# Hymba block with short convolution, chunked state-space mixing and gated feed-forward network

A Trainium2 kernel in Tile, and a series of changes to it. Each change is traced through the code, then its result is given.

The kernel normalises and transposes the tokens, projects them with weights split into a high and a low F32R part, and sends projected rows through convolutions or a gate on ScalarE and VectorE to DRAM scratch. A chunked state-space scan, gated rows and an output projection then give the hidden state that is stored in `d_h`. The feed-forward part splits its input into four quarters `b11`, `b12`, `b21`, `b22` in `xr`, and forms each 2 by 2 block product from seven products on the operands `B1`, `T1` to `T4` and `B22`. `first(q)` runs the two products on the two pairs of `B1` and `rest(q)` the other five for each of 11 values of `q`, with partial sums in four PSUM slots of tag `pr`. Pools that close hand their bytes to pools opened later, and the scheduler derives the waits from the reads and writes that each tile receives in code order.

## The inputs

The reference program's inputs, by name, type and shape:

~~~text
x_prompt: float32 [1, 1024, 1024]
x_sample: float32 [8, 8, 1024]
state_sconv: float32 [1, 8, 2, 512]
state_ssm_conv: float32 [1, 8, 3, 1536]
state_ssm: float32 [1, 8, 2, 8, 64, 128]
meta_tokens: float32 [16, 1024]
norm_mix_pre: float32 [1, 1024]
norm_mix_post: float32 [1, 1024]
w_in: float32 [1, 1024, 4112]
sconv_w: float32 [1, 3, 512]
sconv_norm: float32 [1, 512]
ssm_conv_w: float32 [1, 4, 1536]
ssm_conv_b: float32 [1, 1536]
dt_bias: float32 [1, 16]
A_log: float32 [1, 16]
D_skip: float32 [1, 16]
ssm_norm: float32 [1, 1024]
w_out: float32 [1, 1536, 1024]
norm_ffn_pre: float32 [1, 1024]
norm_ffn_post: float32 [1, 1024]
w_gate: float32 [1, 1024, 2816]
w_up: float32 [1, 1024, 2816]
w_down: float32 [1, 2816, 1024]
~~~

## The kernel

This version passes the check below. Parts that the changes do not touch are left out, as marked.

~~~python
from contextlib import ExitStack
import concourse.bass as bass
import concourse.tile as tile
from concourse import mybir
from concourse.masks import make_identity
from concourse._compat import with_exitstack
F32 = mybir.dt.float32
F32R = mybir.dt.float32r
BF16 = mybir.dt.bfloat16
AF = mybir.ActivationFunctionType
ALU = mybir.AluOpType
PSUM = bass.MemoryType.PSUM
DRAM = bass.MemoryType.DRAM
P = 128
DM = 1024
KD = DM // P
NMETA = 16
SEQ = 1024
NCH = SEQ // P
NS = 8
LS = 8
TS0 = NMETA + SEQ
T = TS0 + NS * LS
H = 16
DFF = 2816
NF = DFF // P
EPS = 1e-6
CUTS = [(0, 272), (272, 384), (656, 448)]
NT = 448
TT = [(0, NMETA)] + [(NMETA + P * i, P) for i in range(NCH)] + [(TS0, NS * LS)]
O_GB, O_GC, O_HV, O_Z, O_X, O_DT = 0, 512, 1024, 1536, 2560, 4096
ROW = 1152
HPF = 500
NACC = 2
FM1 = range(8)
FM2 = range(10)
GM = range(4)
YB = 1
SAMP = {1: (0,), 2: (1,), 3: (2, 3), 4: (4, 5), 5: (6,), 6: (7,)}
LATE = (9,)
WIDE = True
SORD = "c0 c1 v0 v1 b0 c2 b1 v2 c3 b2 v3 b3"
RES = [1, 2, 3]
FNS = [5, 6, 7]
CONVS = 6
NSM = 2
HP1, HP2, HP3 = 2000, 200, 500
GROUPS = ((1, 2, 3), (4, 9, 5), (6, 7, 8))
ND = 3
HP4, HP5, HPW = 300, 1000, 300
FILL = [2, 2, 2, 3, 2, 2, 2, 2, 3]
FIN = {4: (1,), 5: (2, 3, 4), 6: (5,), 7: (6,), 8: (7,), 9: (8,)}
@with_exitstack
def hymba_kernel(ctx, tc, x_prompt, x_sample, state_sconv, state_ssm_conv, state_ssm, meta_tokens,
# ... lines 55 to 59 left out
    V, S, G, PE, SY = nc.vector, nc.scalar, nc.gpsimd, nc.tensor, nc.sync
# ... lines 61 to 63 left out
    def x_rows(i):
        if i == 0:
            return meta_tokens
        if i <= NCH:
            return xp[P * (i - 1):P * i, :]
        return xs_in
    def y_rows(i):
        return yp[P * (i - 1):P * i, :] if i <= NCH else ys_out
    cp = ctx.enter_context(tc.tile_pool(name="cp", bufs=1))
    tp = ctx.enter_context(tc.tile_pool(name="tp", bufs=2))
    wpx = tc.tile_pool(name="wp", bufs=1)
    wp = wpx.__enter__()
    dp = ctx.enter_context(tc.tile_pool(name="dp", bufs=1, space=DRAM))
    d_xbc = dp.tile([12, P, T], F32, name="d_xbc")
    d_z = dp.tile([8, P, T], F32, name="d_z")
    d_ya = dp.tile([4, P, T], F32, name="d_ya")
    d_yb = {i: dp.tile([8, P, w], F32, name=f"d_yb{i}") for i, (_, w) in enumerate(TT)}
    d_y = {i: dp.tile([8, P, w], F32, name=f"d_y{i}") for i, (_, w) in enumerate(TT)}
    d_h = {i: dp.tile([w, DM], F32, name=f"d_h{i}") for i, (_, w) in enumerate(TT)}
    d_a = dp.tile([H, NCH + 1, P], F32, name="d_a")
    d_a2 = {n: dp.tile([P, NF // 2, 512], F32, name=f"d_a{n}") for n in (1, 2, 6, 7, 5, 4, 3)}
    d_fs = dp.tile([NF, 2, P, 32], F32, name="d_fs")
    d_t = dp.tile([P, 4, NF // 2, 512], F32, name="d_t")
    lo_turn = [0]
    def minus(out, a, hi, eng=None):
        if eng is None:
            lo_turn[0] += 1
            eng = G if lo_turn[0] % 2 == 0 else V
        eng.tensor_tensor(out=out, in0=a, in1=hi.bitcast(F32), op=ALU.subtract)
    def split_w(src, kk, m, dst=None, eng=None):
        raw = wp.tile([P, kk * m], F32, tag="raw", name="raw", bufs=3)
        SY.dma_start(raw[:, :].rearrange("p (k m) -> p k m", m=m), src)
        if dst is None:
            dst = [wp.tile([P, kk * m], F32R, tag="w" + x, name="w" + x, bufs=2) for x in ("hi", "lo")]
        hi, lo = dst
        S.activation(hi[:, :], raw[:, :], AF.Copy)
        minus(lo[:, :], raw[:, :], hi[:, :], eng)
        return hi, lo
    ident = cp.tile([P, P], F32, name="ident")
    make_identity(nc, ident)
    ones = cp.tile([P, P], F32, name="ones")
    V.memset(ones, 1.0)
    U = cp.tile([P, P], F32, name="U")
    G.affine_select(out=U, in_=ones, compare_op=ALU.is_ge, fill=0.0, base=0,
                    pattern=[[1, P]], channel_multiplier=-1)
    bd8 = cp.tile([P, 64], F32, name="bd8")
# ... lines 110 to 115 left out
    Us = cp.tile([64, 64], F32, name="Us")
    V.tensor_tensor(out=Us, in0=bd8[0:64], in1=U[0:64, 0:64], op=ALU.mult)
    bd64 = cp.tile([P, P], F32, name="bd64")
# ... lines 119 to 121 left out
    I2 = cp.tile([32, H], F32, name="I2")
    V.tensor_tensor(out=I2, in0=ident[0:32, 0:16], in1=ident[0:32, 16:32], op=ALU.add)
    eps_c = cp.tile([P, 1], F32, name="eps_c")
    V.memset(eps_c, EPS)
    mhalf = cp.tile([P, 1], F32, name="mhalf")
    V.memset(mhalf, -0.5)
    def rstd_of(ss, w, d, name):
        v = tp.tile([P, 1], F32, tag="rv", name=name, bufs=4)
        V.tensor_scalar(out=v[:w], in0=ss[:w], scalar1=1.0 / d, scalar2=EPS, op0=ALU.mult, op1=ALU.add)
        r = tp.tile([P, 1], F32, tag="rr", name=name + "r", bufs=4)
        G.tensor_tensor(out=r[:w], in0=v[:w], in1=mhalf[:w], op=ALU.pow)
        return r
    def square_sum(pool, src, w, name):
        junk = pool.tile([P, DM], BF16, tag="junk", name=name + "j", bufs=1)
        ss = tp.tile([P, 1], F32, tag="ss", name=name, bufs=6)
        S.activation(junk[:w, :], src, AF.Square, accum_out=ss[:w])
        return ss
    prow = tc.tile_pool(name="prow", bufs=1, side="right")
    pr = prow.__enter__()
    pearly = tc.tile_pool(name="pearly", bufs=1, side="right")
    pe = pearly.__enter__()
    px = tc.tile_pool(name="px", bufs=1, side="right")
    pxo = px.__enter__()
    xprep = tc.tile_pool(name="xprep", bufs=1)
    xq = xprep.__enter__()
    psx = tc.tile_pool(name="psA", bufs=2, space=PSUM, reuse_waits="tile")
    ps = psx.__enter__()
    xts = {}
    MS = NMETA + NS * LS
    def load_x(i):
        xts[i] = xq.tile([P, DM], F32, tag="tok", name=f"xt{i}", bufs=8)
        if i == 0:
            SY.dma_start(xts[i][:NMETA, :], meta_tokens)
            SY.dma_start(xts[i][NMETA:MS, :], xs_in)
        else:
            SY.dma_start(xts[i], x_rows(i))
    load_x(1)
    pre_bc = xq.tile([P, DM], F32, name="pre_bc")
# ... lines 160 to 162 left out
    xh = [pxo.tile([P, KD, n], F32R, name=f"xh{t}") for t, (_, n) in enumerate(CUTS)]
    xl = [pxo.tile([P, KD, n], F32R, name=f"xl{t}") for t, (_, n) in enumerate(CUTS)]
    def row_tile(name):
        return pr.tile([P, ROW], F32, tag="row", name=name, bufs=5)
    def weights(c0, eng=None):
        return split_w(w_in[:, c0:c0 + P].rearrange("(k p) m -> p k m", p=P), KD, P, eng=eng)
    def big(name):
        return ps.tile([P, DM], F32, tag="big", name=name)
    turn = [0, None]
    def bank(name):
        q = turn[0] % 6
        turn[0] += 1
        if q < 2:
            return ps.tile([P, 512], F32, tag="acc", name=name, bufs=NACC)
        if q % 2 == 0:
            turn[1] = big(name)
        return turn[1][:, (q % 2) * 512:(q % 2) * 512 + 512]
    def project_tile(w_, t, name, wide=False, skip=0):
# ... lines 181 to 184 left out
        acc = bank(f"{name}_{t}") if wide else ps.tile([P, 512], F32, tag="acc", name=f"{name}_{t}", bufs=NACC)
# ... lines 186 to 193 left out
    def project(c0, name, skip=0):
        w_ = weights(c0)
        for t in range(3):
            yield (t,) + project_tile(w_, t, name, skip=skip)
    def parts(t, pad):
        a, n = CUTS[t]
        b = a + n
        out = [(slice(0, min(b, TS0) - a), slice(pad + a, pad + min(b, TS0)))]
        if b > TS0:
            out.append((slice(TS0 - a, n), None))
        return out
    def sample_rows(row, pad):
        return row[:, pad + TS0:pad + TS0 + NS * (pad + LS)].rearrange("p (b i) -> p b i", i=pad + LS)
    def b_i(ap):
        return ap.rearrange("p (b i) -> p b i", i=LS)
    def conv(acc, row, pad, wcol, bcol, wv):
        smp = sample_rows(row, pad)
        for dst, src in ((acc[:, 0:TS0], lambda i: row[:, i:i + TS0]),
                         (b_i(acc[:, TS0:T]), lambda i: smp[:, :, i:i + LS])):
            S.activation(dst, src(pad), AF.Identity, scale=wv[:, wcol(pad):wcol(pad) + 1],
                         bias=0.0 if bcol is None else wv[:, bcol:bcol + 1])
            for i in range(pad):
                V.scalar_tensor_tensor(out=dst, in0=src(i), scalar=wv[:, wcol(i):wcol(i) + 1], in1=dst,
                                       op0=ALU.mult, op1=ALU.add)
    def dt_tile(t):
        c0, n = CUTS[t]
        acc = ps.tile([P, 512], F32, tag="acc", name=f"dt_{t}", bufs=NACC)[:2 * H, :n]
        sl = slice(c0, c0 + n)
        for k in range(KD):
            PE.matmul(acc, wd[:, k, :], xh[t][:, k, :], start=k == 0, stop=False)
            PE.matmul(acc, wd[:, k, :], xl[t][:, k, :], start=False, stop=k == KD - 1)
        V.tensor_copy(dtT[:2 * H, sl], acc)
    def xbc_begin(j, eng=None):
        return j, row_tile(f"xr{j}"), weights(O_X + j * P, eng)
    def xbc_history(st):
        j, row, _ = st
        G.memset(row[:, 0:3], 0.0)
        G.tensor_copy(sample_rows(row, 3)[:, :, 0:3], xhist[:, j, :].rearrange("p (b i) -> p b i", i=3))
    def xbc_tile(st, t, wide=False):
        j, row, w_ = st
        smp = sample_rows(row, 3)
        _, pt = project_tile(w_, t, f"px{j}", wide)
        for pc, rc in parts(t, 3):
            if rc is not None:
                S.activation(row[:, rc], pt[:, pc], AF.Copy)
            else:
                S.activation(smp[:, :, 3:3 + LS], b_i(pt[:, pc]), AF.Copy)
    def xbc_end(st):
        j, row, _ = st
        smp = sample_rows(row, 3)
        acc = row_tile(f"xa{j}")
        G.tensor_copy(xlast[:, j, 0:24].rearrange("p (b i) -> p b i", i=3), smp[:, :, LS:LS + 3])
        G.tensor_copy(xlast[:, j, 24:27], row[:, TS0:TS0 + 3])
        conv(acc, row, 3, lambda i: i * 12 + j, 48 + j, vec)
        S.activation(acc[:, 0:T], acc[:, 0:T], AF.Silu)
        SY.dma_start(d_xbc[j], acc[:, 0:T])
    def norm_x(i):
        xt, w = xts[i], P if i else MS
        r = rstd_of(square_sum(xq, xt[:w, :], w, f"xs{i}"), w, DM, f"xr{i}")
        V.scalar_tensor_tensor(out=xt[:w, :], in0=xt[:w, :], scalar=r[:w], in1=pre_bc[:w, :],
                               op0=ALU.mult, op1=ALU.mult)
    def split_x(i):
        xt, w = xts[i], P if i else MS
        pt = ps.tile([P, KD, P], F32, tag="big", name=f"xT{i}")
        for k in range(KD):
            PE.transpose(pt[:, k, :w], xt[:w, k * P:(k + 1) * P], ident[:w, :w])
        for t0, c0, n in ((TT[i][0], 0, P),) if i else ((0, 0, NMETA), (TS0, NMETA, NS * LS)):
            t = max(q for q in range(3) if CUTS[q][0] <= t0)
            sl = slice(t0 - CUTS[t][0], t0 - CUTS[t][0] + n)
            dh, dl = xh[t][:, :, sl], xl[t][:, :, sl]
            S.activation(dh, pt[:, :, c0:c0 + n], AF.Copy)
            V.tensor_tensor(out=dl, in0=pt[:, :, c0:c0 + n], in1=dh.bitcast(F32), op=ALU.subtract)
    xlast = pe.tile([P, 12, 27], F32, tag="xlast", name="xlast")
    slast = pe.tile([P, 4, 18], F32, tag="slast", name="slast")
    xhist = pe.tile([P, 12, 24], F32, tag="xhist", name="xhist")
    shist = pe.tile([P, 4, 16], F32, tag="shist", name="shist")
    dtT = row_tile("dtT")
    first = []
    norm_x(1)
    norm_x(2)
# ... lines 274 to 276 left out
    wdr = xq.tile([P, KD, H], F32, tag="wdr", name="wdr")
    SY.dma_start(wdr, w_in[:, O_DT:O_DT + H].rearrange("(k p) m -> p k m", p=P))
    wd = xq.tile([P, KD, 2 * H], F32R, tag="wd", name="wd")
    S.activation(wd[:, :, 0:H], wdr, AF.Copy)
    V.tensor_tensor(out=wd[:, :, H:2 * H], in0=wdr, in1=wd[:, :, 0:H].bitcast(F32), op=ALU.subtract)
    split_x(0)
    first.append(xbc_begin(8, G))
    load_x(3)
    norm_x(3)
    first.append(xbc_begin(9, G))
# ... lines 287 to 296 left out
    for hist, flat, r, j0, n in ((xhist, xflat, 24, 0, 6), (xhist, xflat, 24, 6, 6), (shist, sflat, 16, 0, 4)):
        st = row_tile(f"hist{r}{j0}")
        SY.dma_start(st[:r, :n * P], flat[:, j0 * P:(j0 + n) * P])
        pth = ps.tile([P, n, r], F32, tag="small", name=f"pth{r}{j0}", bufs=NSM)
# ... lines 301 to 303 left out
    NV = 84
    vr = xq.tile([NV, P], F32, name="vr")
# ... lines 306 to 310 left out
    hb = cp.tile([P, 3 * H], F32, name="hb")
    for i, v in enumerate((dt_bias, A_log, D_skip)):
        SY.dma_start(hb[:, i * H:(i + 1) * H], v[0].partition_broadcast(P))
    Dp = cp.tile([P, 8], F32, name="Dp")
# ... lines 315 to 317 left out
    Aneg = cp.tile([P, H], F32, name="Aneg")
    S.activation(Aneg, hb[:, H:2 * H], AF.Exp)
    V.tensor_scalar(out=Aneg, in0=Aneg, scalar1=-1.0, scalar2=None, op0=ALU.mult)
    vec = cp.tile([P, NV], F32, name="vec")
    ptv = ps.tile([P, NV], F32, tag="small", name="ptv", bufs=NSM)
# ... lines 323 to 325 left out
    for t in range(3):
# ... lines 327 to 330 left out
        dt_tile(t)
        for st in first:
            xbc_tile(st, t)
    for st, j in zip(first, (8, 9)):
        xbc_history(st)
    xprep.__exit__(None, None, None)
    pfx = tc.tile_pool(name="pf", bufs=1, reuse_waits="tile")
    pf = pfx.__enter__()
    p1 = tc.tile_pool(name="p1", bufs=1, reuse_waits="tile")
    po = p1.__enter__()
    for st in first:
        xbc_end(st)
    def m_tile(name):
        return po.tile([P, 8, P], F32, tag="M", name=name, bufs=3)
    NC2 = NCH + 2
    pd = ps.tile([P, NC2, H], F32, tag="small", name="pd", bufs=NSM)
    for i, (t0, w) in enumerate(TT):
        PE.matmul(pd[:w, i, :], dtT[:2 * H, t0:t0 + w], I2, start=True, stop=True)
    def sc(name):
        return po.tile([P, NC2, H], F32, tag="sc_" + name, name=name)
    dt, a_tok, a_end = sc("dt"), sc("a_tok"), sc("a_end")
    tmp = m_tile("dtmp")[:, :, :].rearrange("p j t -> p (j t)")
    t1, t2, t3, da = (tmp[:, q * NC2 * H:(q + 1) * NC2 * H].rearrange("p (c h) -> p c h", h=H) for q in range(4))
    wdt = po.tile([NMETA, 1, H], F32, tag="wdt", name="wdt")
    V.memset(dt, 0.0)
    def valid(ap):
        return [ap[:, 1:1 + NCH, :], ap[:NMETA, 0:1, :], ap[:NS * LS, NCH + 1:NC2, :]]
    for d, s_, b in zip(valid(dt), valid(pd), (P, NMETA, NS * LS)):
        V.tensor_tensor(out=d, in0=s_, in1=hb[:b, 0:H].unsqueeze(1).to_broadcast([b, d.shape[1], H]), op=ALU.add)
    V.tensor_scalar(out=t1, in0=dt, scalar1=0.0, scalar2=None, op0=ALU.max)
    V.scalar_tensor_tensor(out=t2, in0=t1, scalar=2.0, in1=dt, op0=ALU.mult, op1=ALU.subtract)
    S.activation(t2, t2, AF.Exp, scale=-1.0)
    V.tensor_scalar(out=t3, in0=t2, scalar1=2.0, scalar2=None, op0=ALU.add)
    V.reciprocal(t3, t3)
    V.tensor_tensor(out=t2, in0=t2, in1=t3, op=ALU.mult)
    V.tensor_tensor(out=t3, in0=t2, in1=t2, op=ALU.mult)
    V.tensor_scalar(out=dt, in0=t3, scalar1=1.0 / 17.0, scalar2=None, op0=ALU.mult)
    for k in range(7, 0, -1):
        V.scalar_tensor_tensor(out=dt, in0=dt, scalar=1.0 / (2 * k + 1), in1=t3, op0=ALU.add, op1=ALU.mult)
    V.scalar_tensor_tensor(out=dt, in0=dt, scalar=1.0, in1=t2, op0=ALU.add, op1=ALU.mult)
    V.scalar_tensor_tensor(out=dt, in0=dt, scalar=2.0, in1=t1, op0=ALU.mult, op1=ALU.add)
    V.tensor_tensor(out=da, in0=dt, in1=Aneg[:, :].unsqueeze(1).to_broadcast([P, NC2, H]), op=ALU.mult)
    for dst, lhs in ((a_tok, (U, U[0:NMETA, 0:NMETA], Us)), (a_end, (ones, ones[0:NMETA, 0:NMETA], bd8[0:64]))):
        pc = ps.tile([P, NC2, H], F32, tag="small", name="pc", bufs=NSM)
        for o, l, r_, d in zip(valid(pc), lhs, valid(da), valid(dst)):
            PE.matmul(o.rearrange("p c h -> p (c h)"), l, r_.rearrange("p c h -> p (c h)"), start=True, stop=True)
            V.tensor_copy(d, o)
    cdec = po.tile([P, NCH, H], F32, tag="cdec", name="cdec")
# ... lines 379 to 385 left out
    aTs = po.tile([H, NS * LS], F32, tag="soe", name="aTs")
    for c0, n in ((0, 4), (4, 4), (8, 1)):
        pa = ps.tile([P, 4, P], F32, tag="small", name=f"pa{c0}", bufs=NSM)
# ... lines 389 to 403 left out
    def load_xb(i):
        t0, w = TT[i]
        xb = po.tile([P, 12, P], F32, tag="xb", name=f"xb{i}", bufs=2)
        SY.dma_start(xb[:, :, :w], d_xbc[:, :, t0:t0 + w].rearrange("j p t -> p j t"))
        return xb
    def tokens(xb, i, want_dt):
# ... lines 410 to 413 left out
        pb = ps.tile([P, 2 * P], F32, tag="small", name=f"pb{i}", bufs=NSM)
        for g in range(2):
            PE.transpose(pb[:w, g * P:(g + 1) * P], xb[:, 8 + g, :w], ident)
        bt = po.tile([P, 2 * P], F32, tag="btS" if i > NCH else "bt", name=f"bt{i}")
        S.activation(bt[:w], pb[:w], AF.Copy)
        out = [bt]
        for wgt, nm in ((dt, "xd"), (wdt, "xw")):
            o = po.tile([P, DM], F32, tag=nm, name=f"{nm}{i}")
# ... lines 422 to 430 left out
    def y_of(i, xb, bt, xd, off):
# ... lines 432 to 434 left out
        if smp:
            E = po.tile([P, 8, NS * LS], F32, tag="ES", name="ES")
            y = po.tile([P, 8, NS * LS], F32, tag="yS", name="yS")
        else:
            E = po.tile([P, 8, P], F32, tag="E", name=f"E{i}")
            y = po.tile([P, 8, P], F32, tag="y", name=f"y{i}", bufs=YB)
# ... lines 441 to 444 left out
        pcb = ps.tile([P, 2, P], F32, tag="small", name=f"pcb{i}", bufs=NSM)
        cb = po.tile([P, 2, P], F32, tag="cb", name=f"cb{i}")
# ... lines 447 to 452 left out
        for g in range(2):
            M = m_tile(f"M{i}{g}")
# ... lines 455 to 464 left out
            V.tensor_tensor(out=mg, in0=mg, in1=cb[:w, g, :w].unsqueeze(1).to_broadcast([w, 8, w]), op=ALU.mult)
            Ms.append(M)
        if not smp:
            po_ = big(f"po{i}")
            pov = po_.rearrange("p (j t) -> p j t", j=8)
            off(pov)
        for j in range(8):
            S.activation(y[:, j, :w], xb[:, j, :w], AF.Copy, scale=Dp[:, j:j + 1])
        if not smp:
            V.tensor_tensor(out=E, in0=pov, in1=E, op=ALU.mult)
        pd_ = big(f"pd{i}")
# ... lines 476 to 480 left out
        if not smp:
            G.tensor_tensor(out=y, in0=y, in1=E, op=ALU.add)
# ... lines 483 to 486 left out
    def finish(i):
        t0, w = TT[i]
        y = pf.tile([P, 8, P], F32, tag="yf", name=f"yf{i}")
        SY.dma_start(y[:, :, :w], d_y[i][:, :, :].rearrange("j p t -> p j t"))
        zt = pf.tile([P, 8, P], F32, tag="zt", name=f"zt{i}")
        SY.dma_start(zt[:, :, :w], d_z[:, :, t0:t0 + w].rearrange("j p t -> p j t"))
        yv = y[:, :, :w]
        (G if i in FM1 else V).tensor_tensor(out=yv, in0=yv, in1=zt[:, :, :w], op=ALU.mult)
        sq = zt
        S.activation(sq[:, :, :w], yv, AF.Square)
        sg = pf.tile([P, 2, P], F32, tag="sg", name=f"sg{i}")
        V.tensor_reduce(out=sg[:, :, :w], in_=sq[:, :, :w].rearrange("p (g j) t -> p g t j", g=2),
                        axis=mybir.AxisListType.X, op=ALU.add)
        pn = ps.tile([P, 2, P], F32, tag="small", name=f"pn{i}", bufs=NSM)
        PE.matmul(pn[:, :, :w], ones, sg[:, :, :w], start=True, stop=True)
        S.activation(sg[:, :, :w], pn[:, :, :w], AF.Sqrt, bias=eps_c, scale=0.25 / 512)
        V.reciprocal(sg[:, :, :w], sg[:, :, :w])
        for g in range(2):
            yg = y[:, 4 * g:4 * g + 4, :w]
            (G if i in FM2 else V).tensor_tensor(out=yg, in0=yg, in1=sg[:, g, :w].unsqueeze(1).to_broadcast([P, 4, w]), op=ALU.mult)
        SY.dma_start(d_yb[i][:, :, :].rearrange("j p t -> p j t"), yv)
    def states(i, bt, xw):
        t0, w = TT[i]
        st = big(f"st{i}")
        for g in range(2):
            PE.matmul(st[:, g * 512:(g + 1) * 512], bt[:w, g * P:(g + 1) * P], xw[:w, g * 512:(g + 1) * 512],
                      start=True, stop=True)
        return st
    def heads(ap):
        return ap.rearrange("p (h e) -> p h e", h=H)
# ... lines 517 to 519 left out
    Sp = po.tile([P, DM], F32, tag="S", name="S0", bufs=2)
    V.tensor_copy(Sp, st)
    def z_rows():
        for j in range(8):
            row = row_tile(f"z{j}")
            for t, sl, pt in project(O_Z + j * P, f"pz{j}", NMETA):
                with tc.high_priority(offset=HPF):
                    S.activation(row[:, sl], pt, AF.Tanh, scale=0.5)
                    V.scalar_tensor_tensor(out=row[:, sl], in0=row[:, sl], scalar=1.0, in1=pt,
                                           op0=ALU.add, op1=ALU.mult)
            SY.dma_start(d_z[j][:, NMETA:T], row[:, NMETA:T])
            yield
    srow = {}
    def sconv_gate(j):
        gc = srow["gc", j] = row_tile(f"gc{j}")
        for t, sl, pt in project(O_GC + j * P, f"pc{j}"):
            with tc.high_priority(offset=HPF):
                S.activation(gc[:, sl], pt, AF.Copy)
    def sconv_conv(j):
        gc, u = srow["gc", j], row_tile(f"u{j}")
# ... lines 540 to 542 left out
        for t, sl, pt in project(O_HV + j * P, f"ph{j}"):
            for pc, rc in parts(t, 2):
                g_ = gc[:, sl.start + pc.start:sl.start + pc.stop]
                with tc.high_priority(offset=HPF):
                    if rc is not None:
                        V.tensor_tensor(out=u[:, rc], in0=pt[:, pc], in1=g_, op=ALU.mult)
                    else:
# ... lines 550 to 553 left out
    def sconv_out(j):
        gc = srow["gc", j]
        for t, sl, pt in project(O_GB + j * P, f"pb{j}", NMETA):
# ... lines 557 to 562 left out
            pn = ps.tile([P, NT], F32, tag="small", name=f"sn{j}{t}", bufs=NSM)[:, :sl.stop - sl.start]
# ... lines 564 to 568 left out
    def sconv_rows():
        for step in SORD.split():
            {"c": sconv_gate, "v": sconv_conv, "b": sconv_out}[step[0]](int(step[1]))
            yield
    def ssd_chunk(i):
# ... lines 574 to 578 left out
        def off(pov):
            for j in range(8):
                PE.matmul(pov[:, j, :], cur[:, j * P:(j + 1) * P], xb[:, 10 + j // 4, :], start=True, stop=True)
        y_of(i, xb, bt, xd, off)
        st = states(i, bt, xw)
        Sn = po.tile([P, DM], F32, tag="S", name=f"S{i}", bufs=2)
# ... lines 585 to 590 left out
    def samples_begin():
# ... lines 592 to 595 left out
        xs2 = po.tile([P, DM], F32R, tag="xs2", name="xs2")
        S.activation(xs2[0:w], xw[:w], AF.Copy)
        G.tensor_tensor(out=xs2[w:2 * w], in0=xw[:w], in1=xs2[0:w].bitcast(F32), op=ALU.subtract)
        bh = po.tile([P, 2 * P], F32R, tag="cb", name="bh")
        S.activation(bh[:w], bt[:w], AF.Copy)
        V.tensor_tensor(out=bt[w:2 * w], in0=bt[:w], in1=bh[:w].bitcast(F32), op=ALU.subtract)
        cs = po.tile([P, 2, NS, 3, LS], BF16, tag="cS", name="cS")
        rest = po.tile([P, 2, P], F32, tag="cb", name="cR")[:, :, :w]
# ... lines 604 to 612 left out
    def sample_state(u, st):
# ... lines 614 to 619 left out
        if u % 2 == 0:
            b1 = po.tile([P, 4, P], F32R, tag="bm1", name=f"bm1{u}")
            b2 = po.tile([w, 4, P], F32R, tag="bm2", name=f"bm2{u}")
# ... lines 623 to 635 left out
        s0t = po.tile([P, 3, DM], BF16, tag="s0t", name=f"s0t{u}")
# ... lines 637 to 654 left out
        pv = ps.tile([P, 8, 3, LS], F32, tag="small", name=f"so{u}", bufs=NSM)
# ... lines 656 to 659 left out
        t = po.tile([P, 2, 4 * LS], F32, tag="soe", name=f"soe{u}")
# ... lines 661 to 666 left out
    def conv_states():
        for q in range(2):
            pt = big(f"xlp{q}")
            for j in range(6):
                PE.transpose(pt[0:27, j * P:(j + 1) * P], xlast[:, 6 * q + j, :], ident)
            o = m_tile(f"xlo{q}")[0:27, :, :].rearrange("p j t -> p (j t)")[:, 0:6 * P]
            V.tensor_copy(o, pt[0:27, 0:6 * P])
            sl = slice(q * 6 * P, (q + 1) * 6 * P)
            SY.dma_start(o_xc_s[0].flatten_outer_dims()[:, sl], o[0:24, :])
            SY.dma_start(o_xc_p[0, 0][:, sl], o[24:27, :])
    def final_state():
        pt = big("fsp")
        for j in range(8):
            PE.transpose(pt[:, j * P:(j + 1) * P], Sp[:, j * P:(j + 1) * P], ident)
        o = po.tile([P, DM], F32, tag="xw", name="fso")
        S.activation(o, pt, AF.Copy)
        SY.dma_start(o_s_p[0, 0].rearrange("g e p n -> (g e p) n").rearrange("(j q) n -> q j n", q=P),
                     o[:, :].rearrange("p (j n) -> p j n", j=8))
    def fills():
        yield from z_rows()
        yield from sconv_rows()
# ... lines 688 to 708 left out
    pmx = tc.tile_pool(name="pm", bufs=1, reuse_waits="tile")
# ... lines 710 to 714 left out
    pt = ps.tile([P, 4, P], F32, tag="small", name="slp", bufs=NSM)
# ... lines 716 to 725 left out
    NH = 4 * P
    pb = ctx.enter_context(tc.tile_pool(name="pb", bufs=1, side="right", reuse_waits="tile"))
    pxrx = [tc.tile_pool(name=f"pxr{n}", bufs=1, side="right", reuse_waits="tile") for n in range(2)]
    pxr = [x.__enter__() for x in pxrx]
    phx = tc.tile_pool(name="ph", bufs=1, side="right", reuse_waits="tile")
    ph = phx.__enter__()
    W2 = 2 * NS * LS
    def merge(dst, src, w, name, pool):
        tmp = pool.tile([NS * LS, 512], F32, tag="mtmp", name=name, bufs=1)
        S.activation(tmp, src[w:2 * w], AF.Copy)
        V.tensor_tensor(out=dst, in0=src[:w], in1=tmp, op=ALU.add)
    post_bc = ph.tile([P, DM], F32, name="post_bc")
    SY.dma_start(post_bc, norm_mix_post[0].partition_broadcast(P))
    ffn_bc = ph.tile([P, DM], F32, name="ffn_bc")
    SY.dma_start(ffn_bc, norm_ffn_pre[0].partition_broadcast(P))
    xr = [[pxr[n].tile([P, 4, HT], F32, name=f"xr{q}{n}") for n in range(2)] for q in range(2)]
    B1 = [[pb.tile([P, 4, HT], F32R, name=f"B{q}1{x}") for x in "hl"] for q in range(2)]
    shift = pb.tile([P, 24], F32, name="shift")
    V.memset(shift, 0.0)
    def two(ap):
        return ap.rearrange("p (c n) -> p c n", c=2)
    def flat(ap):
        return ap.rearrange("p c n -> p (c n)")
    def etile(tag, name, bufs, pool):
        return two(pool.tile([P, HT], F32, tag=tag, name=name, bufs=bufs)[:, :])
    def ptile(tag, name):
        return etile(tag, name, {"p1": 2 * ND, "f11": 1}[tag], pb)
    def h_tile(i, pts):
        t0, w = TT[i]
        h = ph.tile([P, DM], F32, tag="h", name=f"h{i}", bufs=3)
# ... lines 756 to 762 left out
    def residual(i, h):
        t0, w = TT[i]
        r = rstd_of(square_sum(ph, h[:w, :], w, f"ms{i}"), w, DM, f"mr{i}")
        xt = ph.tile([P, DM], F32, tag="tok", name=f"xt2{i}", bufs=3)
        SY.dma_start(xt[:w, :], x_rows(i))
        V.scalar_tensor_tensor(out=h[:w], in0=h[:w], scalar=r[:w], in1=post_bc[:w], op0=ALU.mult, op1=ALU.mult)
        V.tensor_tensor(out=h[:w], in0=h[:w], in1=xt[:w], op=ALU.add)
        SY.dma_start(d_h[i][:, :], h[:w])
    def pieces(i):
        if i <= NCH:
            c0 = (i - 1) % 4 * P
            return [((i - 1) // 4, slice(c0, c0 + P), slice(0, P))]
        return [(n, slice(NH, HT), slice(32 * n, 32 * n + 32)) for n in range(2)]
    psf = []
    def fn_tile(i, h):
        t0, w = TT[i]
        xt = ph.tile([P, DM], F32, tag="tok", name=f"hn{i}", bufs=3)
# ... lines 780 to 782 left out
        if late:
            both = psf[0].tile([P, 2, 512], F32, tag="pr", name=f"fT{i}", bufs=4)
        for q in range(2):
            if late:
                pt = both[:, q, :]
            else:
                pt = ps.tile([P, 512], F32, tag="small", name=f"fT{i}{q}", bufs=NSM)[:, :]
# ... lines 790 to 800 left out
    def load_mix(part, tiles):
        nb = 8 if part == "b" else 4
        for i in sorted(tiles):
            t0, w = TT[i]
            raw = pm.tile([P, nb, P], F32, tag="mr" + part, name=f"mr{part}{i}", bufs=2)
            src = d_yb[i][:, :, :] if part == "b" else d_ya[:, :, t0:t0 + w]
            SY.dma_start(raw[:, :, :w], src.rearrange("j p t -> p j t"))
            mh = pm.tile([P, nb, P], F32R, tag="mh" + part, name=f"mh{part}{i}", bufs=4)
            if w == P:
                ml = pm.tile([P, nb, P], F32R, tag="ml" + part, name=f"ml{part}{i}", bufs=4)
# ... lines 811 to 816 left out
    WG = {"g": w_gate, "u": w_up}
    early = {}
    def early_weights(x, q):
        src = WG[x][:, 2 * q * P:(2 * q + 1) * P].rearrange("(k p) m -> p k m", p=P)
        if q < 2:
            raw = wp.tile([P, KD * P], F32, tag="raw", name=f"we{x}{q}", bufs=3)[:, :].rearrange("p (k m) -> p k m", m=P)
        if q == 0:
            hi, lo = (pm.tile([P, KD, P], F32R, tag=f"m{y}b", name=f"we{x}{y}", bufs=4)[:, :, :] for y in "hl")
        elif q == 1:
            hi, lo = (wp.tile([P, DM], F32R, tag=f"w{y}", name=f"we{x}1{y}", bufs=2)[:, :]
                      .rearrange("p (k m) -> p k m", m=P) for y in ("hi", "lo"))
        else:
            if x == "g":
                early["raw"] = pw_[0].tile([P, KD, 2 * P], F32, tag="raw", name=f"we{q}", bufs=2)
            h = 4 * (x == "u")
            raw = early["raw"][:, h:h + 4, :].rearrange("p k (a m) -> p (k a) m", m=P)
            hi, lo = (pw_[0].tile([P, 2, 4, P], F32R, tag="w", name=f"we{x}{q}{y}", bufs=8)[:, :, :, :]
                      .rearrange("p a k m -> p (a k) m") for y in "hl")
        SY.dma_start(raw, src)
        S.activation(hi, raw, AF.Copy)
        V.tensor_tensor(out=lo, in0=raw, in1=hi.bitcast(F32), op=ALU.subtract)
        early[x, q] = [[[t[:, k, :] for k in range(4 * h, 4 * h + 4)] for t in (hi, lo)] for h in range(2)]
# ... lines 839 to 842 left out
    for gi, tiles in enumerate(GROUPS):
        turn[0] = 2
        accs = {i: [bank(f"o{i}{c}") for c in range(2)] for i in tiles}
        for n, k in enumerate([4, 5, 6, 7, 8, 9, 10, 11, 0, 1, 2, 3]):
            nv = vec[:, 72 + k:73 + k]
            with tc.high_priority(offset=HPW):
                raw = wp.tile([P, DM], F32, tag="raw", name=f"wo{k}", bufs=3)
                SY.dma_start(raw, w_out[k * P:(k + 1) * P, :])
                hi = wp.tile([P, DM], F32R, tag="whi", name=f"woh{k}", bufs=2)
                lo = wp.tile([P, DM], F32R, tag="wlo", name=f"wol{k}", bufs=2)
# ... lines 853 to 879 left out
    NQ = NF // 2
    def wraw(x, q):
        raw = pw.tile([P, KD, 2 * P], F32, tag="raw", name=f"w{x}{q}", bufs=2)
        SY.dma_start(raw, WG[x][:, 2 * q * P:(2 * q + 2) * P].rearrange("(k p) m -> p k m", p=P))
        return [[raw[:, 4 * k:4 * k + 4, m * P:(m + 1) * P] for k in range(2)] for m in range(2)]
    def wsplit(src, name):
        w_ = pw.tile([P, 2, 4, P], F32R, tag="w", name=name, bufs=8)
        S.activation(w_[:, 0], src, AF.Copy)
        V.tensor_tensor(out=w_[:, 1], in0=src, in1=w_[:, 0].bitcast(F32), op=ALU.subtract)
        return [[w_[:, x, k, :] for k in range(4)] for x in range(2)]
    def product(acc, w_, b, start):
        for k in range(4):
            for x, (l, r_) in enumerate(((0, 0), (0, 1), (1, 0))):
                for c in range(2):
                    PE.matmul(acc[:, c, 0:W1], w_[l][k], b[r_][:, k, c * W1:(c + 1) * W1],
                              start=start and k == 0 and x == 0, stop=k == 3 and x == 2,
                              skip_group_check=not start)
    def pacc(name):
        return psf[0].tile([P, 2, 512], F32, tag="pr", name=name, bufs=4)
    p1s = {}
    def store_f(n, q, m, h, f):
        f = flat(f)
        if n:
            SY.dma_start(d_a2[n][:, q], f[:, 0:NH])
        SY.dma_start(d_fs[2 * q + m, h], f[:, NH:HT])
    def first(q, As=None):
        acc, ws = {}, {}
        for x in "gu":
            if As is None:
                ws[x] = early[x, q]
            else:
                A = As[x]
                ws[x] = [wsplit(A[0][0], f"a11{x}{q}"), wsplit(A[0][1], f"a12{x}{q}")]
        for x in "gu":
            acc[x] = pacc(f"x{x}{q}")
            product(acc[x], ws[x][0], B1[0], True)
            p1s[x, q] = ptile("p1", f"p1{x}{q}")
            S.activation(p1s[x, q], acc[x][:, :, 0:W1], AF.Copy)
        for x in "gu":
            product(acc[x], ws[x][1], B1[1], False)
        f = ptile("f11", f"f11{q}")
        S.activation(f, acc["g"][:, :, 0:W1], AF.Silu)
        V.tensor_tensor(out=f, in0=acc["u"][:, :, 0:W1], in1=f, op=ALU.mult)
        store_f(1, q, 0, 0, f)
        return flat(f)
    def sums(x, q, A):
        (a11, a12), (a21, a22) = A
        s2 = pb.tile([P, 4, P], F32, tag="s", name=f"s{x}{q}", bufs=1)
        V.tensor_tensor(out=a21, in0=a11, in1=a21, op=ALU.subtract)
        V.tensor_tensor(out=s2, in0=a22, in1=a21, op=ALU.subtract)
        w6 = wsplit(s2, f"s2{x}{q}")
        w7 = wsplit(a21, f"s3{x}{q}")
        V.tensor_tensor(out=a11, in0=s2, in1=a11, op=ALU.add)
        w5 = wsplit(a11, f"s1{x}{q}")
        V.tensor_tensor(out=a12, in0=a12, in1=s2, op=ALU.subtract)
        w4 = wsplit(a22, f"a22{x}{q}")
        w3 = wsplit(a12, f"s4{x}{q}")
        return w6, w7, w5, w4, w3
    def rest(q, ws, a11):
        Y = {x: pacc(f"y{x}{q}") for x in "gu"}
        u2, u3, Z = {}, {}, {}
        v = lambda a: a[:, :, 0:W1]
        for x in "gu":
            product(Y[x], ws[x][0], T2, True)
            u2[x] = etile("u2", f"u2{x}{q}", 3, pev)
            V.tensor_tensor(out=u2[x], in0=v(Y[x]), in1=p1s[x, q], op=ALU.add)
            if (x, q) == ("g", 0):
                bsplit(T4, b21, u2[x])
        for x in "gu":
            product(Y[x], ws[x][1], T3, False)
            u3[x] = etile("u3", f"u3{x}{q}", 3, pev)
            V.tensor_tensor(out=u3[x], in0=v(Y[x]), in1=p1s[x, q], op=ALU.add)
        for x in "gu":
            Z[x] = pacc(f"z{x}{q}")
            product(Z[x], ws[x][2], T1, True)
            V.tensor_tensor(out=u3[x], in0=v(Z[x]), in1=u3[x], op=ALU.add)
        S.activation(u3["g"], u3["g"], AF.Silu)
        V.tensor_tensor(out=u3["u"], in0=u3["u"], in1=u3["g"], op=ALU.mult)
        store_f(4, q, 1, 1, u3["u"])
        for x in "gu":
            product(Y[x], ws[x][3], T4, False)
        for x in "gu":
            V.tensor_tensor(out=p1s[x, q], in0=v(Y[x]), in1=p1s[x, q], op=ALU.add)
        S.activation(p1s["g", q], p1s["g", q], AF.Silu)
        V.tensor_tensor(out=p1s["u", q], in0=p1s["u", q], in1=p1s["g", q], op=ALU.mult)
        store_f(2, q, 1, 0, p1s["u", q])
        for x in "gu":
            product(Z[x], ws[x][4], B22, False)
        for x in "gu":
            V.tensor_tensor(out=u2[x], in0=v(Z[x]), in1=u2[x], op=ALU.add)
        S.activation(u2["g"], u2["g"], AF.Silu)
        V.tensor_tensor(out=u2["u"], in0=u2["u"], in1=u2["g"], op=ALU.mult)
        store_f(0, q, 0, 1, u2["u"])
        a12, a21, a22, s2 = (flat(t)[:, 0:NH] for t in (p1s["u", q], u2["u"], u3["u"], xr[(q + 1) % 2][0][:, :, :]))
        a11 = a11[:, 0:NH]
        V.tensor_tensor(out=a21, in0=a11, in1=a21, op=ALU.subtract)
# ... lines 976 to 982 left out
    def down_sums(q):
        t = flat(xr[q % 2][0][:, :, :])[:, 0:2048]
        SY.dma_start(t.rearrange("p (k m) -> p k m", k=2), w_down[2 * q * P:(2 * q + 2) * P, :].rearrange("(k p) m -> p k m", p=P))
        b11, b12, b21, b22 = (t[:, n * 512:(n + 1) * 512] for n in range(4))
        V.tensor_tensor(out=b11, in0=b12, in1=b11, op=ALU.subtract)
        V.tensor_tensor(out=b12, in0=b22, in1=b12, op=ALU.subtract)
        V.tensor_tensor(out=b22, in0=b22, in1=b11, op=ALU.subtract)
        V.tensor_tensor(out=b21, in0=b21, in1=b22, op=ALU.subtract)
        SY.dma_start(d_t[:, :, q], t.rearrange("p (n m) -> p n m", n=4))
    psx.__exit__(None, None, None)
    psf.append(ctx.enter_context(tc.tile_pool(name="psF", bufs=1, space=PSUM, reuse_waits="tile")))
    with tc.high_priority(offset=HP4):
        for args in pend:
            residual(*args)
    first(0)
    with tc.high_priority(offset=HP4):
        for args in pend:
            fn_tile(*args)
    first(1)
    phx.__exit__(None, None, None)
    pmx.__exit__(None, None, None)
    pfx.__exit__(None, None, None)
    wpx.__exit__(None, None, None)
    tts = []
    for names in (("T4", "T1"), ("B22", "T3", "T2")):
        pt_ = ctx.enter_context(tc.tile_pool(name="pt" + names[0], bufs=1, reuse_waits="tile"))
        tts += [[pt_.tile([P, 4, HT], F32R, tag=n + x, name=n + x, bufs=1) for x in "hl" if n + x != "T3l"]
                for n in names]
    T4, T1, B22, T3, T2 = tts
    t2 = pt_.tile([P, 4, HT], F32, tag="T3l", name="t2", bufs=1)
    pw = ctx.enter_context(tc.tile_pool(name="pw", bufs=1, reuse_waits="tile"))
    pw_.append(pw)
    def bsplit(dst, src, behind=None):
        if behind is not None:
            S.activation(dst[0][:, 0, 0:1], behind[:, 0, 0:1], AF.Copy)
        S.activation(dst[0], src, AF.Copy)
        V.tensor_tensor(out=dst[1], in0=src, in1=dst[0][:, :, :].bitcast(F32), op=ALU.subtract)
    (b11, b12), (b21, b22) = xr
    V.tensor_tensor(out=b11, in0=b12, in1=b11, op=ALU.subtract)
    V.tensor_tensor(out=t2, in0=b22, in1=b11, op=ALU.subtract)
    for x in "gu":
        early_weights(x, 2)
    bsplit(T2, t2)
    A0 = {x: wraw(x, 0) for x in "gu"}
    ws0 = {x: sums(x, 0, A0[x]) for x in "gu"}
    first(2)
    V.tensor_tensor(out=b21, in0=b21, in1=t2, op=ALU.subtract)
    T3.append(pt_.tile([P, 4, HT], F32R, tag="T3l", name="T3l", bufs=1))
    V.tensor_tensor(out=b12, in0=b22, in1=b12, op=ALU.subtract)
    bsplit(T3, b12)
    bsplit(B22, b22, p1s["u", 2])
    bsplit(T1, b11, p1s["u", 2])
    pxrx[1].__exit__(None, None, None)
    pevx = tc.tile_pool(name="pev", bufs=1, side="right", reuse_waits="tile")
    pev = pevx.__enter__()
    down_sums(0)
    for q in range(NQ):
        if q:
            As = {x: wraw(x, q) for x in "gu"}
        if q >= ND:
            a11 = first(q, As)
        else:
            f = ptile("f11", f"f11r{q}")
            a11 = flat(f)
            SY.dma_start(a11[:, 0:NH], d_a2[1][:, q])
# ... lines 1048 to 1050 left out
    ORDER = (1, 2, 6, 7, 4, 5, 3)
    TIDX = {5: 0, 7: 1, 4: 2, 6: 3}
    BATCH = ((0, 2), (2, 2), (4, 2), (6, 2), (8, 2), (10, 1))
    whole = lambda t: t[:, :, :].rearrange("p k n -> p (k n)")[:, 0:2048]
    sring = [tuple(whole(t)[:, h * 1024:h * 1024 + 1024] for t in a) for a in (B1[0], B1[1], T2, T3) for h in range(2)]
    junk = whole(T1[0])[:, 0:512]
    raws = [pw.tile([P, KD, 2 * P], F32, tag="raw", name=f"draw{n}", bufs=2)[:, :, :].rearrange("p k m -> p (k m)")
            for n in range(2)]
    raws += [pt_.tile([P, 4 * HT], F32, tag="B22" + x, name="drawb" + x, bufs=1) for x in "hl"]
    rturn = [0]
    def draw():
        rturn[0] += 1
        return raws[rturn[0] // 2 % 4][:, rturn[0] % 2 * 1024:rturn[0] % 2 * 1024 + 1024]
    def load(i):
# ... lines 1065 to 1067 left out
        if n in TIDX:
            src = d_t[:, TIDX[n], q0:q0 + k]
        else:
            r, c = {1: (0, 0), 2: (1, 0), 3: (1, 1)}[n]
            src = w_down.rearrange("(k r p) m -> p k r m", r=2, p=P)[:, q0:q0 + k, r, c * 512:(c + 1) * 512]
        SY.dma_start(b.rearrange("p (k m) -> p k m", m=512), src)
        wt = [pw.tile([P, 2, 4, P], F32R, tag="w", name="wd", bufs=8)[:, :, :, :].rearrange("p x k m -> p (x k m)")
              for _ in range(2)]
        out = []
        for x, (hi, lo) in ((a, sring[i % 8]), (b, wt)):
            hi, lo = hi[:, 0:k * 512], lo[:, 0:k * 512]
            S.activation(hi, x, AF.Copy)
            minus(lo, x, hi, V)
            out.append([(hi[:, j * 512:(j + 1) * 512], lo[:, j * 512:(j + 1) * 512]) for j in range(k)])
        loaded[i] = out
    W = NS * LS
    NSR = 4 * HT // P
    fsm = [t[:, :, :].rearrange("p k n -> p (k n)").rearrange("p (j t) -> p j t", t=P) for t in T4]
    def load_fs(q0, k):
        raw = draw()[:, 0:2 * k * W].rearrange("p (j t) -> p j t", t=W)
# ... lines 1088 to 1104 left out
    pd = ctx.enter_context(tc.tile_pool(name="pd", bufs=1, side="right", reuse_waits="tile"))
    c_u2, c_u3, c_11 = (pd.tile([P, 4, 512], F32, name=f"c_{n}") for n in ("u2", "u3", "11"))
    fpost = pd.tile([P, DM], F32, name="fpost")
    SY.dma_start(fpost, norm_ffn_post[0].partition_broadcast(P))
    c_s = pd.tile([NS * LS, DM], F32, name="c_s")
    s_tmp = pd.tile([NS * LS, 512], F32, name="s_tmp")
    rows_ = [flat(ptile("p1", f"c_p1{n}"))[:, 0:512] for n in range(6)]
    c_p1, s_p1 = rows_[0:4], rows_[4]
    hts = [rows_[5], flat(ptile("f11", "c_h1"))[:, 0:512],
           pb.tile([P, 4, P], F32, tag="s", name="c_h2", bufs=1)[:, :, :].rearrange("p k m -> p (k m)")]
    hturn = [0]
    part, v0 = {}, {}
    def finish_half(c, i, dst):
# ... lines 1118 to 1120 left out
        ss = tp.tile([P, 1], F32, tag="ss", name=f"fs{i}{c}", bufs=6)
# ... lines 1122 to 1125 left out
        if c == 0:
            v0[i] = tp.tile([P, 1], F32, tag="v0", name=f"v0{i}", bufs=22)
# ... lines 1128 to 1132 left out
        r = tp.tile([P, 1], F32, tag="rr", name=f"fr{i}", bufs=4)
# ... lines 1134 to 1145 left out
    def merge_s(c, acc, add=None):
        dst = c_s[:, c * 512:(c + 1) * 512]
        if add is not None:
            V.tensor_tensor(out=add, in0=acc, in1=add, op=ALU.add)
            acc = add
        S.activation(s_tmp, acc[W:2 * W], AF.Copy)
        V.tensor_tensor(out=dst, in0=acc[0:W], in1=s_tmp, op=ALU.add)
        finish_half(c, 9, dst)
# ... lines 1154 to 1177 left out
    OPENS = (1, 6, 5)
# ... lines 1179 to 1193 left out
        def mm(t, q, sx, wx):
            st, en = n in OPENS and q == 0, q == NQ - 1
            tl = slice(t * P, (t + 1) * P)
            for x, y in ((0, 0), (0, 1), (1, 0)):
                PE.matmul(accs[t], sx[x][:, tl], wx[y], start=st and x + y == 0, stop=en and x == 1,
                          skip_group_check=n not in OPENS)
        def sblock(j):
            return fsm[j // NSR][:, j % NSR, :]
        def mm_s(q, wx):
            if n not in (1, 2, 5, 3):
                return
            st, en = n in OPENS and q == 0, q == NQ - 1
            for y in range(2):
                PE.matmul(sacc, sblock(2 * q + (n in (2, 3))), wx[y], start=st and y == 0, stop=en and y == 1,
                          skip_group_check=n not in OPENS)
# ... lines 1209 to 1232 left out
_INS = ['x_prompt', 'x_sample', 'state_sconv', 'state_ssm_conv', 'state_ssm', 'meta_tokens',
# ... lines 1234 to 1236 left out
_OUTS = [(1, 1024, 1024), (8, 8, 1024), (1, 1, 2, 512), (1, 1, 3, 1536), (1, 1, 2, 8, 64, 128),
         (1, 8, 2, 512), (1, 8, 3, 1536), (1, 8, 2, 8, 64, 128)]
def kernel(**inputs):
# ... lines 1240 to 1246 left out
    for name in _INS:
        a = _np.ascontiguousarray(inputs[name])
        arrays[f"in_{name}_dram"] = a
        args.append(nc.dram_tensor(f"in_{name}_dram", a.shape, _mybir.dt.from_np(a.dtype), kind="ExternalInput").ap())
    for i, shape in enumerate(_OUTS):
        args.append(nc.dram_tensor(f"out_{i}_dram", shape, _mybir.dt.float32, kind="ExternalOutput").ap())
# ... lines 1253 to 1257 left out
~~~

## The check

Each version is built for the chip and then run in the instruction-level simulator with its race detector on. The run must end, and the outputs must be finite and agree with the reference within bounds. A version can fail by a data race (a PSUM bank conflict among them), a semaphore race, a deadlock, NaN or inf, wrong values, a read of memory that it has not written, or a refusal by the build. The simulator fills memory that was never written with NaN and refuses most reads of bytes that still belong to an earlier tile. Tile gives a tile its slot at its first write; tiles of one tag take their slots in the order in which the code first writes them, while other ready work may be reordered; a deadlock over slots is found when the kernel is built.

## Change 1, to the kernel above

~~~diff
--- before.py
+++ after.py
@@ -943,8 +943,6 @@
             product(Y[x], ws[x][0], T2, True)
             u2[x] = etile("u2", f"u2{x}{q}", 3, pev)
             V.tensor_tensor(out=u2[x], in0=v(Y[x]), in1=p1s[x, q], op=ALU.add)
-            if (x, q) == ("g", 0):
-                bsplit(T4, b21, u2[x])
         for x in "gu":
             product(Y[x], ws[x][1], T3, False)
             u3[x] = etile("u3", f"u3{x}{q}", 3, pev)
~~~

The change deletes from `rest` the call `bsplit(T4, b21, u2[x])` made for `("g", 0)`. Two things are to be checked: whether both tiles of `T4` are written before `product(Y[x], ws[x][3], T4, False)` reads them, and whether every read of `b21` still precedes the reuse of `xr[1][0]` as scratch in `rest` and `down_sums`.

`T4` is the first pair in `tts`: two tiles of 4 planes of 544 floats, 8704 B per partition each, in a pool opened after `wpx.__exit__(None, None, None)`. The deleted call passed `T4` as `dst`; the calls that remain pass `T2`, `T3`, `B22` and `T1`, and `fsm` views `T4` only after the loop over `q`. In `rest(0)`, `product(Y[x], ws[x][3], T4, False)` still hands both tiles to the PE as moving operands. The bytes below them belonged to `wp`, whose `raw` slots took the weight blocks that `early_weights` loads for `q < 2`. The matmul reads the high tile of `T4` over an earlier tile's bytes; a chip would multiply by leftover data.

`b21` is `xr[1][0]`. Its read in `V.tensor_tensor(out=b21, in0=b21, in1=t2, op=ALU.subtract)` is traced before the loop. `rest(0)` takes `xr[(q + 1) % 2][0]` as `s2` after that, and `down_sums` uses the tile for odd `q`, so this place holds. The unwritten operand stops the run.

Verdict: it reads memory that it has not written, or goes out of bounds.

Result: the version read memory that it had not written, or went out of bounds.

~~~text
RuntimeError: Attempt to read data for sbuf tensor T4h_6741 (id: 680) accessed memory that's potentially conflicting with
  - weu1_6405 (line 822, id: 638)
~~~

## Change 2, to the kernel above

~~~diff
--- before.py
+++ after.py
@@ -943,8 +943,6 @@
             product(Y[x], ws[x][0], T2, True)
             u2[x] = etile("u2", f"u2{x}{q}", 3, pev)
             V.tensor_tensor(out=u2[x], in0=v(Y[x]), in1=p1s[x, q], op=ALU.add)
-            if (x, q) == ("g", 0):
-                bsplit(T4, b21, u2[x])
         for x in "gu":
             product(Y[x], ws[x][1], T3, False)
             u3[x] = etile("u3", f"u3{x}{q}", 3, pev)
@@ -1006,32 +1004,28 @@
     tts = []
     for names in (("T4", "T1"), ("B22", "T3", "T2")):
         pt_ = ctx.enter_context(tc.tile_pool(name="pt" + names[0], bufs=1, reuse_waits="tile"))
-        tts += [[pt_.tile([P, 4, HT], F32R, tag=n + x, name=n + x, bufs=1) for x in "hl" if n + x != "T3l"]
-                for n in names]
+        tts += [[pt_.tile([P, 4, HT], F32R, tag=n + x, name=n + x, bufs=1) for x in "hl"] for n in names]
     T4, T1, B22, T3, T2 = tts
-    t2 = pt_.tile([P, 4, HT], F32, tag="T3l", name="t2", bufs=1)
     pw = ctx.enter_context(tc.tile_pool(name="pw", bufs=1, reuse_waits="tile"))
     pw_.append(pw)
-    def bsplit(dst, src, behind=None):
-        if behind is not None:
-            S.activation(dst[0][:, 0, 0:1], behind[:, 0, 0:1], AF.Copy)
+    def bsplit(dst, src):
         S.activation(dst[0], src, AF.Copy)
         V.tensor_tensor(out=dst[1], in0=src, in1=dst[0][:, :, :].bitcast(F32), op=ALU.subtract)
     (b11, b12), (b21, b22) = xr
     V.tensor_tensor(out=b11, in0=b12, in1=b11, op=ALU.subtract)
-    V.tensor_tensor(out=t2, in0=b22, in1=b11, op=ALU.subtract)
+    bsplit(B22, b22)
+    V.tensor_tensor(out=b12, in0=b22, in1=b12, op=ALU.subtract)
+    V.tensor_tensor(out=b22, in0=b22, in1=b11, op=ALU.subtract)
     for x in "gu":
         early_weights(x, 2)
-    bsplit(T2, t2)
+    bsplit(T2, b22)
     A0 = {x: wraw(x, 0) for x in "gu"}
     ws0 = {x: sums(x, 0, A0[x]) for x in "gu"}
+    bsplit(T3, b12)
     first(2)
-    V.tensor_tensor(out=b21, in0=b21, in1=t2, op=ALU.subtract)
-    T3.append(pt_.tile([P, 4, HT], F32R, tag="T3l", name="T3l", bufs=1))
-    V.tensor_tensor(out=b12, in0=b22, in1=b12, op=ALU.subtract)
-    bsplit(T3, b12)
-    bsplit(B22, b22, p1s["u", 2])
-    bsplit(T1, b11, p1s["u", 2])
+    V.tensor_tensor(out=b21, in0=b21, in1=b22, op=ALU.subtract)
+    bsplit(T1, b11)
+    bsplit(T4, b21)
     pxrx[1].__exit__(None, None, None)
     pevx = tc.tile_pool(name="pev", bufs=1, side="right", reuse_waits="tile")
     pev = pevx.__enter__()
~~~

The change drops `t2`, gives `T3l` its own tile, forms the T2 difference in `b22` itself, and moves all operand splits ahead of `rest`. Two things are to be checked: whether each step reading `b22` finds the original or the difference as its formula needs, and whether the splits of `T3`, `T1` and `T4` obtain slots and finish before the products that read them.

`bsplit(B22, b22)` comes first and reads the original quarter for both parts. `V.tensor_tensor(out=b12, in0=b22, in1=b12, op=ALU.subtract)` needs the original too and stands before `b22` is rewritten. Then `b22` becomes itself minus the new `b11`, the difference that `bsplit(T2, b22)` and the subtraction into `b21` need. The scheduler keeps these reads and writes of one tile in code order, so each formula finds its value.

`T3`, `T1` and `T4` have tags of one slot with one tile each, and `T3l` no longer shares. The bytes come from closed pools, used by earlier code. In `pw`, `early_weights(x, 2)` takes 4 of 8 `w` slots and `sums` asks for 10, so the ninth tile waits for `first(2)` and the last two for the first products of `rest(0)`. The matmuls of `first(2)` take their operands only from `early[x, 2]` and `B1`, so no split of `T3`, `T1` or `T4` blocks it. All splits are traced before `rest(0)`, whose products wait for them, and every read of `b12` and `b22` precedes `pxrx[1].__exit__(None, None, None)`.

Verdict: it passes the check.

Result: the version passed the check.

## Change 3, on top of change 2

~~~diff
--- before.py
+++ after.py
@@ -917,7 +917,7 @@
             S.activation(p1s[x, q], acc[x][:, :, 0:W1], AF.Copy)
         for x in "gu":
             product(acc[x], ws[x][1], B1[1], False)
-        f = ptile("f11", f"f11{q}")
+        f = two(xr[1][1][:, 0, :]) if q == 1 else ptile("f11", f"f11{q}")
         S.activation(f, acc["g"][:, :, 0:W1], AF.Silu)
         V.tensor_tensor(out=f, in0=acc["u"][:, :, 0:W1], in1=f, op=ALU.mult)
         store_f(1, q, 0, 0, f)
~~~

The change makes `first(1)` build `f` in plane 0 of `xr[1][1]` instead of in an `f11` tile. Two things are to be checked: whether the DMAs in `store_f` read `f` before anything overwrites that plane, and whether plane 0 of `xr[1][1]` holds no value that a later step still needs as `b22` when `first(1)` writes there.

In `first(1)`, `f` is now a [P, 2, 272] view that fills all 544 columns of plane 0 of `xr[1][1]`. `store_f(1, q, 0, 0, f)` sends columns 0 to 511 to `d_a2[1][:, 1]` and the last 32 to `d_fs`. The next write to the plane is `V.tensor_tensor(out=b22, in0=b22, in1=b11, op=ALU.subtract)`, which the scheduler holds until both DMAs have read it. The stores are safe.

`xr[1][1]` is `b22`, by `(b11, b12), (b21, b22) = xr`. Between `first(1)` and `bsplit(B22, b22)` stand pool exits, new pools and a subtraction into `b11`; these lines do not refill the plane. The split therefore reads, in plane 0, the gated product of `first(1)` where the feed-forward input belongs. `b12`, the rewritten `b22` and `b21` are each computed from it, so `T3`, `T2` and `T4` are wrong as well as `B22`, in one of the four planes that `product` sums over `k`. All 11 calls of `rest` use them and store `d_a2` and sample rows, so prompt and sample outputs come out wrong.

Verdict: it gives wrong values.

Result: the version gave wrong values.

~~~text
output 0 (1, 1024, 1024): relative error 2.384e-01 (under 2e-2 is asked for); farthest at (0, 905, 960): 2.022690773010254 for -1.392928123474121
output 1 (8, 8, 1024): relative error 2.393e-01 (under 2e-2 is asked for); farthest at (4, 0, 723): -2.3065996170043945 for 0.3422897458076477
output 2 (1, 1, 2, 512): relative error 8.950e-07 (under 2e-2 is asked for); farthest at (0, 0, 1, 445): -6.8949151039123535 for -6.8949055671691895
output 3 (1, 1, 3, 1536): relative error 6.001e-07 (under 2e-2 is asked for); farthest at (0, 0, 1, 378): -2.687739372253418 for -2.6877334117889404
output 4 (1, 1, 2, 8, 64, 128): relative error 5.193e-06 (under 2e-2 is asked for); farthest at (0, 0, 1, 5, 40, 23): 0.5042561292648315 for 0.5042616724967957
[cut]
~~~

## Change 4, on top of change 2

~~~diff
--- before.py
+++ after.py
@@ -479,7 +479,7 @@
             PE.matmul(pdv[64 * e:64 * e + 64, h // 2, :w], xd[:w, h * 64:(h + 1) * 64], Ms[h // 8][:w, h % 8, :w],
                       start=True, stop=True)
         if not smp:
-            G.tensor_tensor(out=y, in0=y, in1=E, op=ALU.add)
+            V.tensor_tensor(out=y, in0=y, in1=E, op=ALU.add)
         V.tensor_tensor(out=y[:, :, :w], in0=pdv[:, :, :w], in1=y[:, :, :w], op=ALU.add)
         if smp:
             return E, y
@@ -491,12 +491,13 @@
         zt = pf.tile([P, 8, P], F32, tag="zt", name=f"zt{i}")
         SY.dma_start(zt[:, :, :w], d_z[:, :, t0:t0 + w].rearrange("j p t -> p j t"))
         yv = y[:, :, :w]
-        (G if i in FM1 else V).tensor_tensor(out=yv, in0=yv, in1=zt[:, :, :w], op=ALU.mult)
+        V.tensor_tensor(out=yv, in0=yv, in1=zt[:, :, :w], op=ALU.mult)
         sq = zt
         S.activation(sq[:, :, :w], yv, AF.Square)
         sg = pf.tile([P, 2, P], F32, tag="sg", name=f"sg{i}")
-        V.tensor_reduce(out=sg[:, :, :w], in_=sq[:, :, :w].rearrange("p (g j) t -> p g t j", g=2),
-                        axis=mybir.AxisListType.X, op=ALU.add)
+        sv = sq[:, :, :].rearrange("p (g j) t -> p g j t", g=2)[:, :, :, :w]
+        V.tensor_tensor(out=sv[:, :, 0:2], in0=sv[:, :, 0:2], in1=sv[:, :, 2:4], op=ALU.add)
+        V.tensor_tensor(out=sg[:, :, :w], in0=sv[:, :, 0], in1=sv[:, :, 1], op=ALU.add)
         pn = ps.tile([P, 2, P], F32, tag="small", name=f"pn{i}", bufs=NSM)
         PE.matmul(pn[:, :, :w], ones, sg[:, :, :w], start=True, stop=True)
         S.activation(sg[:, :, :w], pn[:, :, :w], AF.Sqrt, bias=eps_c, scale=0.25 / 512)
@@ -1004,8 +1005,10 @@
     tts = []
     for names in (("T4", "T1"), ("B22", "T3", "T2")):
         pt_ = ctx.enter_context(tc.tile_pool(name="pt" + names[0], bufs=1, reuse_waits="tile"))
-        tts += [[pt_.tile([P, 4, HT], F32R, tag=n + x, name=n + x, bufs=1) for x in "hl"] for n in names]
+        tts += [[pt_.tile([P, 4, HT], F32R, tag=n + x, name=n + x, bufs=1) for x in "hl" if n + x != "T3l"]
+                for n in names]
     T4, T1, B22, T3, T2 = tts
+    t2 = pt_.tile([P, 4, HT], F32, tag="T3l", name="t2", bufs=1)
     pw = ctx.enter_context(tc.tile_pool(name="pw", bufs=1, reuse_waits="tile"))
     pw_.append(pw)
     def bsplit(dst, src):
@@ -1013,19 +1016,22 @@
         V.tensor_tensor(out=dst[1], in0=src, in1=dst[0][:, :, :].bitcast(F32), op=ALU.subtract)
     (b11, b12), (b21, b22) = xr
     V.tensor_tensor(out=b11, in0=b12, in1=b11, op=ALU.subtract)
-    bsplit(B22, b22)
-    V.tensor_tensor(out=b12, in0=b22, in1=b12, op=ALU.subtract)
-    V.tensor_tensor(out=b22, in0=b22, in1=b11, op=ALU.subtract)
+    V.tensor_tensor(out=t2, in0=b22, in1=b11, op=ALU.subtract)
     for x in "gu":
         early_weights(x, 2)
-    bsplit(T2, b22)
+    bsplit(T2, t2)
     A0 = {x: wraw(x, 0) for x in "gu"}
     ws0 = {x: sums(x, 0, A0[x]) for x in "gu"}
+    first(2)
+    V.tensor_tensor(out=b21, in0=b21, in1=t2, op=ALU.subtract)
+    T3.append(pt_.tile([P, 4, HT], F32R, tag="T3l", name="T3l", bufs=1))
+    V.tensor_tensor(out=b12, in0=b22, in1=b12, op=ALU.subtract)
     bsplit(T3, b12)
-    first(2)
-    V.tensor_tensor(out=b21, in0=b21, in1=b22, op=ALU.subtract)
+    for t in (T1, T4, B22):
+        S.activation(t[0][:, 0, 0:1], p1s["u", 2][:, 0, 0:1], AF.Copy)
     bsplit(T1, b11)
     bsplit(T4, b21)
+    bsplit(B22, b22)
     pxrx[1].__exit__(None, None, None)
     pevx = tc.tile_pool(name="pev", bufs=1, side="right", reuse_waits="tile")
     pev = pevx.__enter__()
~~~

The change moves two elementwise steps to `V`, replaces the `tensor_reduce` in `finish` by two adds, and brings back `t2` with later splits behind one-element copies. Two things are to be checked: whether the adds through `sv` leave in `sg` the sum of each group's four blocks, and whether the last read of `t2` precedes the first write of the `T3l` tile sharing its tag.

`sv` views `sq` as [P, 2, 4, w]: two groups of four blocks. The first add leaves block 0 plus block 2 in block 0 and block 1 plus block 3 in block 1; the second puts their sum in `sg`. That is all four blocks once per group, over the `w` columns that `S.activation(sq[:, :, :w], yv, AF.Square)` wrote. The two steps moved to `V` keep their operands, all tiles in SBUF.

`t2` and the `T3l` tile share one slot. `t2` is written first, then read by `bsplit(T2, t2)` and by the subtraction into `b21`. Neither read depends on `T3l`, so `t2` is released and the low half of `bsplit(T3, b12)` gets the slot. `b22` is no longer overwritten, so the subtraction into `b12` and the split into `B22` read the original quarter. The one-element copies read `p1s["u", 2]`, which `first(2)` writes without `T1`, `T4` or `B22`, and each copied element is overwritten by the full split that follows. The splits of `b12` and `b22` precede the exit of their pool, and all operands precede `rest(0)`.

Verdict: it passes the check.

Result: the version passed the check.
